# A change to a kernel

A Trainium2 kernel in raw Bass. Each change is traced through the code before it is run; then its result is given, and at the end why.

## The inputs

From the reference program:

~~~python
D_MODEL = 1024
BATCH = 1
SEQ = 512
DEPTH = 1
CHUNK = 64
N_META = 16
Q_BLOCK = 128
HEAD_DIM = 64
N_HEADS_FOX = 8
N_HEADS_SB = 8
WIDTH_FOX = N_HEADS_FOX * HEAD_DIM
WIDTH_SB = N_HEADS_SB * HEAD_DIM
D_FF = 2816
CONV_WIDTH = 3
EPS = 1e-6
SPLIT_SIZES = (WIDTH_FOX, WIDTH_FOX, WIDTH_FOX, N_HEADS_FOX,
               WIDTH_SB, WIDTH_SB, WIDTH_SB, D_MODEL, D_MODEL)
PROJ_WIDTH = sum(SPLIT_SIZES)
SPLIT_POINTS = tuple(sum(SPLIT_SIZES[:i + 1]) for i in range(len(SPLIT_SIZES) - 1))
PLE_DIM = 256
GLA_HEADS = 4
GLA_DK = 128
GLA_DV = 256
GLA_LOWRANK = 16
GLA_TAU = 16.0
GLA_CHUNK = 64
DSA_HEADS = 8
DSA_LATENT = 128
IDX_HEADS = 8
IDX_DIM = 64
TOPK_MAX = 256
REL_BUCKETS = 32
REL_MAX_DIST = 128
IN_SIZES = (
    GLA_HEADS * GLA_DK,
    GLA_HEADS * GLA_DK,
    GLA_HEADS * GLA_DV,
    GLA_HEADS * GLA_DV,
    GLA_LOWRANK,
    DSA_HEADS * DSA_LATENT,
    DSA_LATENT,
    IDX_HEADS * IDX_DIM,
    IDX_DIM,
    IDX_HEADS,
    2 * D_MODEL,
)
def setup_inputs(seed=0):
    out = dict(first_inputs(seed))
    for name, value in second_inputs(seed + 1).items():
        if name != "x":
            out[name + "_2"] = value
    return out
def setup_inputs(seed=0):
    import zlib
    import numpy as np
    out = dict(_drawn_inputs(seed))
    spreads = {}
    factors = {'conv_b': 3.174,
     'ffn1_norm_2': 4.269,
     'mix_norm_2': 2.676,
     'gla_alpha_b_2': 7.122,
     'gla_out_norm_2': 6.235,
     'ckv_norm_2': 8.0,
     'ffn2_norm_2': 5.075,
     'ple_norm_2': 8.0}
    for name, (base, spread) in spreads.items():
        noise = np.random.default_rng([zlib.crc32(name.encode()), seed]).standard_normal(out[name].shape)
        drawn = base * np.exp(spread * noise) if base else spread * noise
        out[name] = __import__('jax').numpy.asarray(drawn.astype(out[name].dtype))
    for name, factor in factors.items():
        out[name] = (out[name] * factor).astype(out[name].dtype)
    return out
~~~

## The kernel

This version passes the check below. Parts that the changes do not touch are left out, as marked.

~~~python
import math
from contextlib import ExitStack
import numpy as np
import concourse.bass as bass
from concourse import mybir
F32 = mybir.dt.float32
F32R = mybir.dt.float32r
I32 = mybir.dt.int32
ALU = mybir.AluOpType
ACT = mybir.ActivationFunctionType
AX = mybir.AxisListType
P = 128
D = 1024
KC = D // P
META = 16
SEQ = 512
# ... lines 17 to 19 left out
OLD = P - META
TN = T1 - SKIP
HALF = 256
XROW = 576
X_FROM = 8
BANK = 512
FF = 2816
FC = FF // P
EPS = 1e-6
# ... lines 29 to 34 stand in the diff
U_VB = U_QKB + 4
U_GATES = U_VB + 2
U_O = U_GATES + 8
U_WOUT = U_O + 4
U_UP = U_WOUT + 4
U_DOWN = U_UP + FC
U_END1 = U_DOWN + FC // 2
U_PLEP = U_END1
U_F1I = U_PLEP + 1
U_F1O = U_F1I + FC
U_GQK = U_F1O + FC // 2
U_GV = U_GQK + 4
# ... lines 47 to 54 left out
U_MIXO = U_DSAO + 4
U_F2I = U_MIXO + 4
U_F2O = U_F2I + FC
U_PLEG = U_F2O + FC // 2
U_END = U_PLEG + 4
(G_PRE, G_MIX, G_FFN, G_POST, G_F1, G_MIX2, G_GLA, G_F2, G_PLE, G_FIN) = range(0, 80, 8)
# ... lines 61 to 67 left out
C_N = C_BF + 3
class Count:
    def __init__(self, eng, sem):
        self.eng, self.sem, self.n, self.turn = eng, sem, 0, 0
    def up(self, ins):
        ins.then_inc(self.sem, 1)
        self.n += 1
        return self.n
    def wait(self, value=None):
        self.eng.wait_ge(self.sem, self.turn + (self.n if value is None else value))
    def enter(self, turns_done, per_turn):
        self.first, self.per = self.n, per_turn
        self.turn = turns_done * per_turn
    def leave(self, turns):
        assert self.n == self.first + self.per
        self.n, self.turn = self.first + self.per * turns, 0
# ... lines 84 to 91 left out
def down_units(w):
    v = w.reshape(w.shape[0] // (2 * P), 2, P, D).transpose(0, 2, 1, 3)
    return [np.ascontiguousarray(v).reshape(-1, P, UT * P)]
# ... lines 95 to 99 left out
def pairs_up(w):
    starts = []
# ... lines 102 to 107 stand in the diff
    w = v["w_in"][0]
    units = std_units(w, run_of(0, 8)) + row_units(w, 1024)
    units += std_units(w, run_of(1544, 8)) + row_units(w, 2568)
    units += std_units(w, run_of(3080, 16))
    fw = w[:, 1536:1544].reshape(KC, P, 8).transpose(1, 0, 2).reshape(P, KC * 8)
    tokens = np.concatenate([v["meta_tokens"], v["x"][0]])
    h0 = tokens.T.reshape(KC, P, T1).transpose(1, 0, 2).reshape(P, KC * T1)
    h0 = np.concatenate([columns(v["norm_gains"][0][0]), np.zeros((P, HG - KC), np.float32), h0], axis=1)
# ... lines 116 to 122 stand in the diff
    narrow = [w[:, 4112:4240], w[:, 4752:4824], decay, np.zeros((D, 8), np.float32), decay, decay]
    aw = np.zeros((P, BANK), np.float32)
    stacked = np.zeros((P, 2), np.float32)
# ... lines 126 to 131 left out
    units += std_units(w, run_of(4824, 8))
    units += std_units(v["gla_w_out_2"][0], run_of(0, 8))
    units += std_units(w, run_of(4240, 4)) + std_units(w, run_of(3088, 8))
# ... lines 135 to 141 stand in the diff
    g = v["norm_gains"][0]
    bf = np.zeros((P, 1), np.float32)
# ... lines 144 to 146 left out
    cvec = np.concatenate([columns(a) for a in gains] + [columns(v["ckv_norm_2"][0]), columns(v["gla_alpha_b_2"][0])]
                          + [columns(v["conv_w"][0][t]) for t in range(3)] + [columns(v["conv_b"][0]), bf, stacked],
                          axis=1)
# ... lines 150 to 152 left out
    return {"wstream": stream, "h0": h0, "fw": fw, "cvec": cvec,
            "alpha_w": aw, "rel_bias": v["rel_bias_2"],
            "p2": np.ascontiguousarray(v["p_2"][0, 0].T.reshape(2, P, SEQ).transpose(1, 0, 2)),
            "ident_c": ident, "masks_c": masks, "gmask_c": gmask, "onehot_c": onehot}
def build(nc, wstream, h0, fw, cvec, alpha_w, rel_bias, p2, ident_c, masks_c, gmask_c, onehot_c, out):
# ... lines 158 to 164 stand in the diff
        place = {"at": 16512}
        def at(name, shape, dt=F32, offset=None):
            size = int(np.prod(shape[1:])) * 4
            if offset is None:
                offset = place["at"]
                place["at"] += (size + 31) // 32 * 32
            return nc.alloc_sbuf_tensor_at(name, list(shape), dt, offset=offset)
# ... lines 172 to 177 stand in the diff
        x_loads = [(0, 1), (1, 2), (2, 3), (3, 5), (5, KC)]
        x_at = place["at"]
# ... lines 180 to 183 left out
        arena = place["at"]
# ... lines 185 to 188 left out
        cv = at("cv", [P, C_N])
        per = at("per", [P, 48])
# ... lines 191 to 194 left out
        temp = place["at"]
# ... lines 196 to 212 left out
        def bank(i, n=1):
            return ps[:, i * BANK:(i + n) * BANK]
# ... lines 215 to 238 left out
        fox_pt = [at(f"fox_pt{i}", [P, BANK], offset=att + 16 * T1 + 2048 * i) for i in range(2)]
# ... lines 240 to 246 left out
        sb_l = [at(f"sb_l{i}", [P, BANK], offset=att + 2048 * i) for i in range(2)]
# ... lines 248 to 251 left out
        sb_a = [at(f"sb_a{i}", [P, BANK], offset=att + 16 * T1 + 2048 * i) for i in range(2)]
# ... lines 253 to 260 left out
        x2hi = at("x2hi", [P, KC, SEQ], F32R, offset=x_at)
        x2lo = at("x2lo", [P, KC, SEQ], F32R, offset=x_at + 4 * KC * SEQ)
# ... lines 263 to 272 left out
            return nt[0:2] if hd % 2 else sq[0:2]
        def sum_place(T):
# ... lines 275 to 282 stand in the diff
        first_up = at("first_up", [P, 4, TN], offset=arena + 4 * FC * SEQ + 24576)
        sqa1 = at("sqa1", [P, KC, TN], offset=arena + 4 * FC * SEQ + 4096)
        fold = at("fold", [P, SEQ], offset=temp + 12672)
# ... lines 286 to 288 left out
        xr_hi = at("xr_hi", [P, KC, SEQ], F32R, offset=arena + 16384)
        xr_lo = at("xr_lo", [P, KC, SEQ], F32R, offset=arena + 49152)
# ... lines 291 to 350 left out
        scratch = nc.dram_tensor("bias_rows", (8, 640), F32)
# ... lines 352 to 369 left out
        SBI = [None]
# ... lines 371 to 454 left out
        QUARTERED = [0, 1, U_QKB, U_VB + 1, U_GATES, U_UP + 1, U_UP + 2, U_PLEP, U_F1I, U_F1I + 1, U_F1I + 2, U_PLEG + 3]
# ... lines 456 to 487 left out
        EARLY, LATE = slice(0, HALF), slice(HALF, SEQ)
# ... lines 489 to 492 left out
        def pair(ap):
            return ap.rearrange("p (c n) -> p c n", c=2)
        def norm_places(n):
            T, at_ = NORMS[n]
# ... lines 497 to 501 left out
        NORMS = [(T1, 2), (TN, 2 * up0), (TN, 2 * (1 - up0)), (SEQ, 2 * (1 - f1)), (SEQ, 2 * (1 - f1) + 1),
                 (SEQ, 6), (SEQ, 2 * (1 - f2) + 1), (SEQ, 6)]
        LAST_BY_PE = [1, 3]
        FOLDED = [2, 4, 5, 6, 7]
        RAW = {4: 2 * KC, 5: 3 * KC, 6: 5 * KC, 7: 6 * KC}
# ... lines 507 to 519 left out
        def hview(k):
            return h[:, k, META:T1]
        block = ctx.enter_context(nc.Block())
        @block.sync
        def _(sp):
# ... lines 525 to 545 left out
        def _(pool):
            def low_part(b, q, w=BANK):
                cols = slice(q * w, (q + 1) * w)
                return nc.gpsimd.tensor_tensor(wlo[b][:, cols], raw[b][:, cols], whi[b][:, cols].bitcast(F32),
                                               ALU.subtract)
# ... lines 551 to 557 left out
            for q in range(4):
                if q < 3:
                    pool.wait_ge(sig("hi_first"), 3 + q + 1)
                    low_part(1, q).then_inc(sig("lo_first"), 1)
                else:
                    pool.wait_ge(sig("hi_done"), 2)
                    low_part(1, q).then_inc(sig("lo_done"), 1)
            def low_parts(u, w):
                n = BANK // w
                for q in range(4):
                    if u in HI_FIRST and q < 3:
                        pool.wait_ge(sig("hi_first"), 3 * HI_FIRST.index(u) + q + 1)
                    elif q == 0 or u in HI_FIRST:
                        pool.wait_ge(sig("hi_done"), u + 1)
# ... lines 572 to 577 left out
            def low_pairs(first, last):
                with pool.Fori(first, last) as i:
                    for b in range(2):
                        pool.wait_ge(sig("hi_done"), i * 2 + (b + 1))
# ... lines 582 to 591 stand in the diff
                    if u == U_UP + 1:
                        for part, (a, z) in enumerate(MIX_PARTS):
                            pool.wait_ge(sig("norm_mean"), part + 1)
# ... lines 595 to 597 left out
                    if u == U_UP + 1:
                        pool.wait_ge(sig("hi_first"), 3 * HI_FIRST.index(u) + 1)
                        low_part(u % 2, 0).then_inc(sig("lo_first"), 1)
# ... lines 601 to 607 left out
                    if u == U_F1I:
                        pool.wait_ge(sig("hi_done"), u + 1)
                        for _, q in FIRST_LOW[0:2]:
                            low_part(0, q).then_inc(sig("lo_first"), 1)
                        pool.wait_ge(sig("hi_first"), 3 * HI_FIRST.index(u + 1) + 1)
                        low_part(1, 0).then_inc(sig("lo_first"), 1)
                    elif u != U_F1I + 1:
                        if u == U_F1I + 2:
                            pool.wait_ge(sig("lo_done"), u)
# ... lines 617 to 623 stand in the diff
                cols = slice(2 * part, 2 * part + 2)
                nc.gpsimd.tensor_tensor(out_root[:, cols], out_mean[:, cols], half_col.to_broadcast([P, 2]), ALU.pow
                                        ).then_inc(sig("root_out"), 1)
        @block.scalar
        def _(act):
            step = Count(act, sig("act_step"))
            norms, roots = [1], [1]
            def weights_hi(b, pair, first=False):
                act.wait_ge(sig(f"raw_ready{b}"), pair * 16 + 16 * b)
                if not first:
                    act.wait_ge(sig("unit_done"), pair * 2 + (b - 1))
                nc.scalar.copy(whi[b][:], raw[b][:]).then_inc(sig("hi_done"), 1)
            def hi_of(u):
                if u < n_units:
                    weights_hi(u % 2, u // 2, u < 2)
# ... lines 639 to 668 left out
            def squares(view, T, wait_source, late):
# ... lines 670 to 682 left out
                total, _ = norm_places(n)
# ... lines 684 to 887 left out
            def hidden_act(i, first, unit0, done, func):
                b = unit0 % 2
                weights_hi(b, i + ((unit0 - b) // 2 + 1))
                act.wait_ge(sig("gate_ready"), i + (done + 1))
                if not first:
                    act.wait_ge(sig("prod"), i + done)
                return func(i)
            def conv_gate(i):
                nc.scalar.activation(cg[:], cg[:], ACT.Gelu_apprx_tanh).then_inc(sig("gate_act"), 1)
            def hidden_hi(i, unit0, done):
                b = (unit0 + 1) % 2
                weights_hi(b, i + ((unit0 + 1 - b) // 2 + 1))
                act.wait_ge(sig("prod"), i + (done + 1))
                nc.scalar.copy(hhi[:, bass.ds(i * 2, 2), :], cvl[:]).then_inc(sig("hid_hi"), 1)
# ... lines 902 to 973 left out
            def swiglu(unit0, layer, n):
                done = layer * (FC // 2)
                def silu(i):
                    nc.scalar.activation(gact[:], cg[:], ACT.Silu).then_inc(sig("gate_act"), 1)
                if layer == 1:
                    for q in range(4):
                        hi_piece(unit0 + 2, q)
                    store_ple(1)
                    hi_of(unit0 + 3)
                    store_ple(2)
                    folded_root(n)
                else:
                    hi_of(unit0 + 2)
                    folded_root(n)
# ... lines 988 to 1000 stand in the diff
            nc.scalar.preload_act_table_set("natural_log_exp_and_others")
            raw_x(G_MIX2, "down_evac", lambda k: KC + k + 1, range(6), xh=xr_hi, squared=sqa2)
# ... lines 1003 to 1278 left out
        def _(dve):
# ... lines 1280 to 1282 left out
            def add_square(n, k):
                T, _ = NORMS[n]
# ... lines 1285 to 1299 left out
            def refined(total, share, done=None, to=None):
                n = roots[0]
                roots[0] += 1
                T = total.shape[-1]
# ... lines 1304 to 1327 left out
            def raw_low(gain, k, base, view=hview, xh=x2hi, xl=x2lo):
                T = view(k).shape[-1]
                dve.wait_ge(sig("xhi_ready"), base + k + 1)
                vec.scalar_tensor_tensor(out=xl[:, k, 0:T], in0=view(k), scalar=cv[:, gain + k:gain + k + 1],
                                         in1=xh[:, k, 0:T].bitcast(F32), op0=ALU.mult, op1=ALU.subtract
                                         ).then_inc(sig("x_ready"), 1)
# ... lines 1334 to 1347 left out
            def by_fold(dst, src):
                scale = fold[:].rearrange("p (a n) -> p a n", a=1).to_broadcast([P, 2, SEQ])
                return vec.tensor_tensor(dst, pair(src), scale, ALU.mult)
# ... lines 1351 to 1538 left out
                        vec.tensor_scalar(p_, p_, fox_c[:, 2, col:col + 1], None, ALU.mult).then_inc(sig("fox_norm"), 1)
# ... lines 1540 to 1569 left out
                    vec.tensor_tensor(corner_p[:], z, corner_l[:, T1 - 1::-1], ALU.subtract).then_inc(sig("sb_sp"), 1)
# ... lines 1571 to 1742 left out
                vec.tensor_tensor(cvl[:], cvl[:], cg[:], ALU.mult).then_inc(sig("prod"), 1)
# ... lines 1744 to 1773 left out
            def weights_low(k):
                if k in LATER_LOW:
                    u, q = LATER_LOW[k]
                    cols = slice(q * BANK, (q + 1) * BANK)
                    if k == 4:
                        dve.wait_ge(sig("lo_first"), LO_ORDER.index(FIRST_LOW[2]) + 1)
                    if u == U_F1I + 1 and q < 3:
                        dve.wait_ge(sig("hi_first"), 3 * HI_FIRST.index(u) + q + 1)
                    else:
                        dve.wait_ge(sig("hi_done"), u + 1)
                    vec.tensor_tensor(wlo[u % 2][:, cols], raw[u % 2][:, cols], whi[u % 2][:, cols].bitcast(F32),
                                      ALU.subtract).then_inc(sig("lo_first" if q < 3 else "lo_done"), 1)
# ... lines 1786 to 1815 stand in the diff
                    else:
                        dve.wait_ge(sig("unit_done"), unit0 + FC + FC // 2)
                    vec.scalar_tensor_tensor(out=hview(m), in0=bank(m), scalar=0.5, in1=hview(m),
                                             op0=ALU.mult, op1=ALU.add).then_inc(sig("down_evac"), 1)
                    if m >= 1:
# ... lines 1821 to 1827 stand in the diff
                dve.wait_ge(sig("unit_done"), u + 1)
                if u > U_GQK:
# ... lines 1830 to 1854 left out
            at_ = 2 * (U_GQK % 2) * BANK
# ... lines 1856 to 2082 left out
            for c in range(4):
# ... lines 2084 to 2094 left out
                vec.tensor_tensor(tc_[:], tc_[:], g1[:, 2 * c:2 * c + 2, :], ALU.add).then_inc(sig("my_ready"), 1)
                dve.wait_ge(sig("my_hi"), c + 1)
                vec.tensor_tensor(myl[:, 2 * c:2 * c + 2, :], tc_[:], myh[:, 2 * c:2 * c + 2, :].bitcast(F32),
                                  ALU.subtract).then_inc(sig("my_lo"), 1)
            for c in range(4):
# ... lines 2100 to 2102 left out
                vec.tensor_tensor(hc, hc, pair(bank(2 * (u % 2), 2)), ALU.add).then_inc(sig("evac2"), 1)
                dve.wait_ge(sig("evac2"), u - U_GQK + 1)
                for k in (2 * c, 2 * c + 1):
# ... lines 2106 to 2112 stand in the diff
                dve.wait_ge(sig("pg_evac"), KC + n + 1)
                for k in chunks:
                    step.up(vec.tensor_tensor(sgp[:, k, :], sgp[:, k, :], ple[:, k, :], ALU.mult))
                    step.wait()
                    vec.tensor_tensor(hview(k), hview(k), sgp[:, k, :], ALU.add).then_inc(sig("ple_added"), 1)
# ... lines 2118 to 2193 left out
        def _(pe):
            mm = nc.tensor.matmul
            norms = [1]
            def tile_products(slot, tile, places, xh, xl, first, last):
                cols = slice(tile * P, (tile + 1) * P)
                for p_, (w, xx) in enumerate(((whi, xh), (whi, xl), (wlo, xh))):
                    for dst, tok in places:
                        ins = mm(dst, w[slot][:, cols], xx(tok), start=first and p_ == 0, stop=last and p_ == 2,
                                 skip_group_check=True)
                return ins
            def places_of(b, c, T):
                if T == TN:
                    r = regions[:, 2 * b + c, :]
                    return [(r[:, LO:BANK], slice(0, HALF)), (r[:, BANK:LO + TN], slice(HALF, TN))]
                return [(bank(2 * b + c), slice(0, SEQ))]
# ... lines 2209 to 2213 left out
            def unit(b, T, xh, xl, x_base=None, chunks=2, x_sig="x_ready", to=None, sums=None, x_step=1, quarters=None,
                     sums_at=4):
                order = [(c, k) for c in range(chunks) for k in range(KC)]
                if x_base is not None:
                    order = [(c, k) for k in range(KC) for c in range(2)]
                for c, k in order:
                    if quarters is not None and c == 0 and k % 2 == 0:
                        low_ready(quarters, k // 2)
                    if sums is not None and (c, k) == (0, sums_at):
                        sums()
                    if x_base is not None and c == 0:
                        pe.wait_ge(sig(x_sig), x_base + x_step * k + 1)
                    ins = tile_products(b, 2 * k + c, places_of(b if to is None else to, c, T),
                                        lambda tok: xh[:, k, tok], lambda tok: xl[:, k, tok],
                                        k == 0, k == KC - 1)
                ins.then_inc(sig("unit_done"), 1)
            def norm():
                n = norms[0]
                norms[0] += 1
                T, _ = NORMS[n]
# ... lines 2234 to 2456 left out
            for n in range(SB_STEPS):
# ... lines 2458 to 2524 left out
                if m >= 0:
# ... lines 2526 to 2530 left out
                    else:
                        for q, (head, i, _) in enumerate(SBI[m]):
                            col = 0 if q == 0 else BANK - P * (i + 1)
                            for b in range(i + 1):
                                for x in range(2):
                                    vc = slice(64 * (head + x), 64 * (head + x) + 64)
                                    ins = mm(dst[rows_of(x), P * q:P * q + P], vb[:, b, vc],
                                             sb_a[x][:, col + b * P:col + (b + 1) * P], start=(b == 0), stop=(b == i),
                                             skip_group_check=True)
# ... lines 2540 to 2602 left out
            def raw_pair(unit0, x_base, order, T, xh, xl, to):
                b, seen = unit0 % 2, set()
                for q, k in order:
# ... lines 2606 to 2608 left out
                    elif ("unit", q) not in seen:
                        pe.wait_ge(sig("lo_done"), unit0 + q + 1)
# ... lines 2611 to 2613 left out
                    for c in range(2):
                        ins = tile_products((b + q) % 2, 2 * k + c, places_of(to + q, c, T), lambda tok: xh[:, k, tok],
                                            lambda tok: xl[:, k, tok], k == 0, k == KC - 1)
# ... lines 2617 to 2628 stand in the diff
                        if freed is not None:
                            pe.wait_ge(sig(freed), count)
                        for kk in range(2):
                            row = j * 2 + kk
                            ins = tile_products(b, kk * KC + m, [(bank(m), slice(0, SEQ))],
                                                lambda tok: hid_row(hhi, row, tok), lambda tok: hid_row(hlo, row, tok),
                                                first and kk == 0, last and kk == 1)
                        if last and m < KC - 1:
# ... lines 2637 to 2648 stand in the diff
                    j = FC // 2 - rest + q
                    if q == rest - 1:
                        pe.wait_ge(sig("hid_lo"), pairs)
                    pe.wait_ge(sig("lo_done"), unit0 + j + 1)
                    two((unit0 + j) % 2, j, False, j == FC // 2 - 1).then_inc(sig("unit_done"), 1)
            def hid_row(t, row, tok):
                if isinstance(row, int):
                    return t[:, row, tok]
                return t[:, bass.ds(row, 1), tok].rearrange("p a n -> p (a n)")
            def first_high(q, half):
                for c in range(2):
                    dst, tok = places_of(q, c, TN)[half]
                    mm(dst, whi[(U_UP + q) % 2][:, c * P:(c + 1) * P], fhi[:, 0, tok], start=True, stop=False,
                       skip_group_check=True)
            def first_low(q):
                for c in range(2):
                    for w, xx in ((whi, flo), (wlo, fhi)):
                        for dst, tok in places_of(q, c, TN):
                            mm(dst, w[(U_UP + q) % 2][:, c * P:(c + 1) * P], xx[:, 0, tok], start=False, stop=False,
                               skip_group_check=True)
# ... lines 2669 to 2672 left out
            pe.wait_ge(sig("hi_first"), 3 * HI_FIRST.index(U_UP + 1) + 1)
# ... lines 2674 to 2715 left out
                                        lambda tok: phi[:, kk, tok], lambda tok: plo[:, kk, tok], kk == 0, kk == 1)
                ins.then_inc(sig("ple_done" if m < KC - 1 else "unit_done"), 1)
# ... lines 2718 to 2744 stand in the diff
            swiglu(U_F1I, 1, after_ple)
            def units(u0, n, xh, xl, x_base=None, x_sig="x_ready", x_step=1):
                def one(b, i, wait_out, base=None):
                    pe.wait_ge(sig("lo_done"), i + (u0 + 1))
                    if wait_out:
                        pe.wait_ge(sig("evac2"), i + (u0 - 1 - U_GQK))
                    unit(b, SEQ, xh, xl, base, x_sig=x_sig, x_step=x_step)
# ... lines 2752 to 2771 left out
            for u in range(U_GV, U_SPC):
                half, first = (u - U_GV) // 2, (u - U_GV) % 2 == 0
# ... lines 2774 to 2777 left out
                for j in range(4):
                    for k in range(4):
                        tok, cols = slice(j * P, (j + 1) * P), slice(k * BANK, (k + 1) * BANK)
                        for p_, (xx, ww) in enumerate(((x2hi, whi), (x2lo, whi), (x2hi, wlo))):
                            ins = mm(gv_bank(half, j), xx[:, k if first else k + 4, tok], ww[u % 2][:, cols],
                                     start=(first and k == 0 and p_ == 0), stop=(not first and k == 3 and p_ == 2),
                                     skip_group_check=True)
# ... lines 2785 to 3087 left out
    return np.eye(P, dtype=np.float32), masks.astype(np.float32), packed, onehot
# ... lines 3089 to 3107 left out
~~~

## The check

Each version is built for the chip and then run in the instruction-level simulator with its race detector on. The run must end, and the outputs must be finite and agree with the reference within bounds. A version can fail by a data race, a semaphore race, a deadlock, NaN or inf, wrong values, a read of memory that it has not written, or a refusal by the build. The simulator fills memory that was never written with NaN and refuses most reads of bytes that still belong to an earlier tile.

## Change 1, to the kernel above

~~~diff
--- before.py
+++ after.py
@@ -29,6 +29,7 @@
 NEG = -1e30
 UT = 16
 HG, HBASE = 16, 128
+SEVEN_FROM = 3
 U_QKA = 0
 U_VA = U_QKA + 4
 U_QKB = U_VA + 2
@@ -102,6 +103,13 @@
     for i in range(0, FC, 2):
         starts += [P * i, P * i + P, FF + P * i, FF + P * i + P]
     return std_units(w, starts)
+def seven_units(w):
+    units = pairs_up(w)
+    for i in range(2 * SEVEN_FROM, FC, 2):
+        v = units[i].reshape(P, KC, 2, P)
+        quarters = [v[:, 0:4, 0], v[:, 4:8, 0], v[:, 4:8, 1], v[:, 0:4, 1]]
+        units[i] = np.ascontiguousarray(np.concatenate(quarters, axis=1)).reshape(1, P, UT * P)
+    return units
 def columns(v):
     return np.asarray(v).reshape(-1, P).T
 def layout(v):
@@ -116,7 +124,7 @@
     units += std_units(np.concatenate([v["w_o_fox"][0], v["w_o_sb"][0]]), run_of(0, 8))
     units += std_units(v["w_out"][0], run_of(0, 8))
     units += pairs_up(v["w_up"][0]) + down_units(v["w_down"][0]) + chunk_pairs(v["ple_w_proj_2"][0])
-    units += pairs_up(v["ffn1_w_in_2"][0]) + down_units(v["ffn1_w_out_2"][0])
+    units += seven_units(v["ffn1_w_in_2"][0]) + down_units(v["ffn1_w_out_2"][0])
     w = v["mix_w_in_2"][0]
     units += std_units(w, run_of(0, 8)) + row_units(w, 1024) + row_units(w, 1536)
     decay = w[:, 3072:3088]
@@ -135,7 +143,7 @@
     units += std_units(w, run_of(5848, 8))
     units += std_units(v["dsa_w_out_2"][0], run_of(0, 8))
     units += std_units(v["mix_w_out_2"][0], run_of(0, 8))
-    units += pairs_up(v["ffn2_w_in_2"][0]) + down_units(v["ffn2_w_out_2"][0])
+    units += seven_units(v["ffn2_w_in_2"][0]) + down_units(v["ffn2_w_out_2"][0])
     units += std_units(v["ple_w_gate_2"][0], run_of(0, 8))
     stream = np.concatenate(units)
     assert stream.shape[0] == U_END
@@ -158,7 +166,18 @@
     n_units = wstream.shape[0]
     with ExitStack() as ctx:
         signals = {}
+        SEVENS = FC // 2 - SEVEN_FROM
+        LATER = {"chunk_free": ("fox_s", 33, 7), "xn_ready": ("fox_max", 33, 8), "xn_hi": ("fox_exp", 33, 8),
+                 "xn_lo": ("fox_norm", 33, 8), "t_sum": ("fox_pt", 34, 4), "t_hi": ("fox_t", 33, 4),
+                 "t_lo": ("sb_a", 23, 4), "s_sum": ("sb_abs", 21, 4 * SEVENS), "a_hi": ("sb_acc", 21, SEVENS),
+                 "s_low": ("sb_l", 21, 3 * SEVENS), "part_done": ("sb_sp", 21, 3 * SEVENS),
+                 "p1_read": ("sb_sum", 16, SEVENS)}
+        def since(name, layer):
+            _, old, per = LATER[name]
+            return old + per * (layer - 1)
         def sig(name):
+            if name in LATER:
+                name = LATER[name][0]
             if name not in signals:
                 signals[name] = ctx.enter_context(nc.semaphore(name))
             return signals[name]
@@ -172,6 +191,7 @@
         raw = [at(f"raw{b}", [P, UT * P]) for b in range(2)]
         whi = [at(f"whi{b}", [P, UT * P], F32R) for b in range(2)]
         wlo = [at(f"wlo{b}", [P, UT * P], F32R) for b in range(2)]
+        ssum = at("ssum", [P, 4 * BANK], offset=place["at"] - 8 * UT * P)
         h_all = at("h_all", [P, HBASE + KC * T1])
         hg = h_all[:, HBASE - HG:]
         h = h_all[:, HBASE:].rearrange("p (k t) -> p k t", t=T1)
@@ -275,8 +295,19 @@
             return sq_sum1[:] if T == TN else sq_sum[:, 0:T]
         hhi = at("hhi", [P, FC, SEQ], F32R, offset=arena)
         hlo = at("hlo", [P, FC, SEQ], F32R, offset=arena + 4 * FC * SEQ)
+        hid = at("hid", [P, FC, SEQ], offset=arena + 4 * FC * SEQ)
+        xn = at("xn", [P, KC, SEQ], offset=arena)
+        thi = at("thi", [P, 4, 4, HALF], F32R, offset=arena)
+        tsum = at("tsum", [P, 4, 4, HALF], offset=arena + 16384)
+        tlo = at("tlo", [P, 4, 4, HALF], F32R, offset=arena + 16384)
+        sxh = at("sxh", [P, 3 * BANK], F32R, offset=arena + 32768)
+        sxl = at("sxl", [P, 3 * BANK], F32R, offset=arena + 38912)
+        wsum = at("wsum", [P, HALF], offset=temp + 8224)
+        vsum = at("vsum", [P, 2, HALF], offset=temp + 8224 + 4 * HALF)
+        psum1 = at("psum1", [P, HALF], offset=temp + 8224 + 12 * HALF)
         cg = at("cg", [P, 2, SEQ], offset=temp)
         gact = at("gact", [P, 2, SEQ], offset=temp + 4096)
+        cgf, gactf = (t[:].rearrange("p a n -> p (a n)") for t in (cg, gact))
         cvl = at("cvl", [P, 2, SEQ], offset=temp + 8224)
         up = at("up", [P, 2, TN], offset=temp + 4096)
         fold1 = at("fold1", [P, TN], offset=temp + 12672)
@@ -582,10 +613,36 @@
                         for q in range(3):
                             low_part(b, q)
                         low_part(b, 3).then_inc(sig("lo_done"), 1)
+            def low_sevens(unit0, layer):
+                first = unit0 // 2 + SEVEN_FROM
+                with pool.Fori(first, first + SEVENS) as i:
+                    pool.wait_ge(sig("a_hi"), i + (since("a_hi", layer) + 1 - first))
+                    for q in range(3):
+                        cols = slice(q * BANK, (q + 1) * BANK)
+                        nc.gpsimd.tensor_tensor(sxl[:, cols], raw[0][:, cols], sxh[:, cols].bitcast(F32), ALU.subtract)
+                    pool.wait_ge(sig("hi_done"), i * 2 + 1)
+                    cols = slice(3 * BANK, 4 * BANK)
+                    nc.gpsimd.tensor_tensor(wlo[0][:, cols], ssum[:, cols], whi[0][:, cols].bitcast(F32), ALU.subtract
+                                            ).then_inc(sig("lo_done"), 1)
+                    pool.wait_ge(sig("hi_done"), i * 2 + 2)
+                    for q in range(3):
+                        low_part(1, q)
+                    low_part(1, 3).then_inc(sig("lo_done"), 1)
+            def low_range(first, last):
+                at_ = first
+                for unit0, layer in ((U_F1I, 1), (U_F2I, 2)):
+                    sevens = unit0 // 2 + SEVEN_FROM
+                    if first <= sevens < last:
+                        if at_ < sevens:
+                            low_pairs(at_, sevens)
+                        low_sevens(unit0, layer)
+                        at_ = sevens + SEVENS
+                if at_ < last:
+                    low_pairs(at_, last)
             pair0 = 1
             for i in sorted({u // 2 for u in PIECE}):
                 if pair0 < i:
-                    low_pairs(pair0, i)
+                    low_range(pair0, i)
                 if 2 * i == n_units - 1:
                     break
                 for u in (2 * i, 2 * i + 1):
@@ -617,7 +674,7 @@
                         low_parts(u, PIECE.get(u, BANK))
                 pair0 = i + 1
             if pair0 < n_units // 2:
-                low_pairs(pair0, n_units // 2)
+                low_range(pair0, n_units // 2)
             low_parts(n_units - 1, PIECE[n_units - 1])
             for part in range(2):
                 pool.wait_ge(sig("mean_out"), part + 1)
@@ -988,13 +1045,60 @@
                     hi_of(unit0 + 3)
                 if layer == 1:
                     store_ple(3)
-                act.wait_ge(sig("gate_ready"), done + 1)
+                ready = FC // 2 + 10 * (layer - 1)
+                def plain_hi(i):
+                    b = unit0 % 2
+                    act.wait_ge(sig("raw_ready0"), (i + (unit0 // 2 + 1)) * 16)
+                    act.wait_ge(sig("unit_done"), i * 2 + (unit0 + 1))
+                    nc.scalar.copy(sxh[:], raw[b][:, 0:3 * BANK]).then_inc(sig("a_hi"), 1)
+                def sums_hi(i):
+                    act.wait_ge(sig("s_sum"), i * 4 + (since("s_sum", layer) - 4 * SEVEN_FROM + 8))
+                    nc.scalar.copy(whi[0][:], ssum[:]).then_inc(sig("hi_done"), 1)
+                def silu_first(i):
+                    act.wait_ge(sig("prod"), i + done)
+                    nc.scalar.activation(gactf[:, 0:HALF], bank(0)[:, 0:HALF], ACT.Silu)
+                def silu_rest(i):
+                    act.wait_ge(sig("gate_ready"), i + ready)
+                    nc.scalar.activation(gactf[:, HALF:], cgf[:, HALF:], ACT.Silu).then_inc(sig("gate_act"), 1)
+                def hidden_high(i):
+                    act.wait_ge(sig("prod"), done + i + 1)
+                    nc.scalar.copy(hhi[:, 2 * i:2 * i + 2, :], hid[:, 2 * i:2 * i + 2, :]).then_inc(sig("hid_hi"), 1)
+                act.wait_ge(sig("gate_ready"), ready + 1)
                 silu(0)
+                hi_of(unit0 + 4)
+                for k in range(KC):
+                    act.wait_ge(sig("xn_ready"), since("xn_ready", layer) + k + 1)
+                    if k < KC - 1:
+                        act.wait_ge(sig("chunk_free"), since("chunk_free", layer) + k + 1)
+                    else:
+                        act.wait_ge(sig("unit_done"), unit0 + 4)
+                    nc.scalar.copy(x2hi[:, k, :], xn[:, k, :]).then_inc(sig("xn_hi"), 1)
+                hi_of(unit0 + 5)
+                act.wait_ge(sig("gate_ready"), ready + 2)
                 act.wait_ge(sig("prod"), done + 1)
-                nc.scalar.copy(hhi[:, 0:2, :], cvl[:]).then_inc(sig("hid_hi"), 1)
-                with act.Fori(1, FC // 2) as i:
-                    hidden_act(i, False, unit0, done, silu)
-                    hidden_hi(i, unit0, done)
+                silu(1)
+                act.wait_ge(sig("t_sum"), since("t_sum", layer) + 4)
+                for t in range(4):
+                    nc.scalar.copy(thi[:, t], tsum[:, t]).then_inc(sig("t_hi"), 1)
+                plain_hi(2)
+                act.wait_ge(sig("prod"), done + 2)
+                nc.scalar.activation(gact[:], pair(bank(0, 2)), ACT.Silu).then_inc(sig("gate_act"), 1)
+                sums_hi(2)
+                hi_of(unit0 + 7)
+                with act.Fori(SEVEN_FROM, FC // 2 - 1) as i:
+                    plain_hi(i)
+                    silu_first(i)
+                    sums_hi(i)
+                    silu_rest(i)
+                    weights_hi(1, i + (unit0 // 2 + 1))
+                hi_of(unit0 + FC)
+                silu_first(FC // 2 - 1)
+                silu_rest(FC // 2 - 1)
+                for i in range(5):
+                    hidden_high(i)
+                hi_of(unit0 + FC + 1)
+                for i in range(5, FC // 2):
+                    hidden_high(i)
                 for u in range(unit0 + FC, unit0 + FC + FC // 2 - 1):
                     hi_of(u + 2)
             swiglu(U_F1I, 1, 4)
@@ -1786,30 +1890,113 @@
             add_normed(G_POST, SEQ, META, KC, mix, low_after_ple, weights_low)
             folded_sums(4)
             folded_norm(4, fold)
-            def swiglu(unit0, layer, after_down):
-                done = layer * (FC // 2)
-                def one(i, first):
-                    gate, value = (2, 3) if first else (unit0 % 2, 1 - unit0 % 2)
+            def swiglu(unit0, layer, gain, after_down):
+                done, vals = layer * (FC // 2), FC // 2 + 2 * (layer - 1)
+                add = vec.tensor_tensor
+                def folded_gate(i):
+                    dve.wait_ge(sig("unit_done"), 2 * i + unit0 + 1)
+                    if i:
+                        dve.wait_ge(sig("gate_act"), i + done)
+                    by_fold(cg[:], bank(0 if i else 4, 2)).then_inc(sig("gate_ready"), 1)
+                def folded_value(i):
+                    dve.wait_ge(sig("unit_done"), 2 * i + unit0 + 2)
+                    dve.wait_ge(sig("prod"), i + done)
+                    by_fold(cvl[:], bank(2 if i else 6, 2)).then_inc(sig("val_ready"), 1)
+                def folded_product(i):
+                    dve.wait_ge(sig("val_ready"), vals + i + 1)
+                    dve.wait_ge(sig("gate_act"), i + (done + 1))
+                    vec.tensor_tensor(hid[:, 2 * i:2 * i + 2, :], cvl[:], gact[:], ALU.mult).then_inc(sig("prod"), 1)
+                def product(i):
+                    dve.wait_ge(sig("unit_done"), i * 2 + (unit0 + 2))
+                    dve.wait_ge(sig("gate_act"), i + (done + 1))
+                    vec.tensor_tensor(hid[:, bass.ds(i * 2, 2), :], pair(bank(2, 2)), gact[:], ALU.mult
+                                      ).then_inc(sig("prod"), 1)
+                def t_low(t):
+                    dve.wait_ge(sig("t_hi"), since("t_hi", layer) + t + 1)
+                    vec.tensor_tensor(tlo[:, t], tsum[:, t], thi[:, t].bitcast(F32), ALU.subtract
+                                      ).then_inc(sig("t_lo"), 1)
+                def weight_sums(i):
+                    a11, a12, a22, a21 = [raw[0][:, q * BANK:(q + 1) * BANK] for q in range(4)]
+                    s1, s2, s3, s4 = [ssum[:, q * BANK:(q + 1) * BANK] for q in range(4)]
+                    summed = since("s_sum", layer) - 4 * SEVEN_FROM + 4
+                    dve.wait_ge(sig("raw_ready0"), (i + (unit0 // 2 + 1)) * 16)
                     dve.wait_ge(sig("unit_done"), i * 2 + (unit0 + 1))
-                    if not first:
-                        dve.wait_ge(sig("gate_act"), i + done)
-                    by_fold(cg[:], bank(2 * gate, 2)).then_inc(sig("gate_ready"), 1)
-                    dve.wait_ge(sig("unit_done"), i * 2 + (unit0 + 2))
-                    dve.wait_ge(sig("hid_lo"), i + done)
-                    by_fold(cvl[:], bank(2 * value, 2)).then_inc(sig("val_ready"), 1)
-                    dve.wait_ge(sig("val_ready"), i + (done + 1))
-                    dve.wait_ge(sig("gate_act"), i + (done + 1))
-                    vec.tensor_tensor(cvl[:], cvl[:], gact[:], ALU.mult).then_inc(sig("prod"), 1)
-                    dve.wait_ge(sig("prod"), i + (done + 1))
-                    dve.wait_ge(sig("hid_hi"), i + (done + 1))
-                    vec.tensor_tensor(hlo[:, bass.ds(i * 2, 2), :], cvl[:],
-                                      hhi[:, bass.ds(i * 2, 2), :].bitcast(F32), ALU.subtract
+                    add(s1, a21, a22, ALU.add).then_inc(sig("s_sum"), 1)
+                    add(s3, a11, a21, ALU.subtract).then_inc(sig("s_sum"), 1)
+                    dve.wait_ge(sig("s_sum"), i * 4 + (summed + 1))
+                    add(s2, s1, a11, ALU.subtract).then_inc(sig("s_sum"), 1)
+                    dve.wait_ge(sig("s_sum"), i * 4 + (summed + 3))
+                    add(s4, a12, s2, ALU.subtract).then_inc(sig("s_sum"), 1)
+                def weight_lows(i):
+                    dve.wait_ge(sig("hi_done"), i * 2 + (unit0 + 3))
+                    for q in range(3):
+                        cols = slice(q * BANK, (q + 1) * BANK)
+                        vec.tensor_tensor(wlo[0][:, cols], ssum[:, cols], whi[0][:, cols].bitcast(F32), ALU.subtract
+                                          ).then_inc(sig("s_low"), 1)
+                def gate_of_parts(i):
+                    parts = since("part_done", layer) - 3 * SEVEN_FROM
+                    dve.wait_ge(sig("part_done"), i * 3 + (parts + 1))
+                    vec.tensor_copy(psum1[:], bank(0)[:, 0:HALF]).then_inc(sig("p1_read"), 1)
+                    dve.wait_ge(sig("p1_read"), i + (since("p1_read", layer) - SEVEN_FROM + 1))
+                    step.up(add(wsum[:], bank(5)[:, 0:HALF], psum1[:], ALU.add))
+                    dve.wait_ge(sig("part_done"), i * 3 + (parts + 2))
+                    step.wait()
+                    twice = wsum[:].rearrange("p (a n) -> p a n", a=1).to_broadcast([P, 2, HALF])
+                    step.up(add(vsum[:], pair(bank(1)), twice, ALU.add))
+                    dve.wait_ge(sig("gate_act"), i + done)
+                    step.wait()
+                    step.up(add(cgf[:, 3 * HALF:], bank(1)[:, HALF:], vsum[:, 0], ALU.add))
+                    dve.wait_ge(sig("part_done"), i * 3 + (parts + 3))
+                    add(pair(cgf[:, HALF:3 * HALF]), pair(bank(4)), vsum[:], ALU.add).then_inc(sig("gate_ready"), 1)
+                def hidden_low(i):
+                    dve.wait_ge(sig("hid_hi"), done + i + 1)
+                    rows = slice(2 * i, 2 * i + 2)
+                    vec.tensor_tensor(hlo[:, rows, :], hid[:, rows, :], hhi[:, rows, :].bitcast(F32), ALU.subtract
                                       ).then_inc(sig("hid_lo"), 1)
-                one(0, True)
+                folded_gate(0)
+                folded_value(0)
+                folded_product(0)
+                for k in range(KC):
+                    vec.scalar_tensor_tensor(out=xn[:, k, :], in0=hview(k), scalar=cv[:, gain + k:gain + k + 1],
+                                             in1=fold[:], op0=ALU.mult, op1=ALU.mult).then_inc(sig("xn_ready"), 1)
+                folded_gate(1)
+                for k in range(KC):
+                    dve.wait_ge(sig("xn_hi"), since("xn_hi", layer) + k + 1)
+                    vec.tensor_tensor(x2lo[:, k, :], xn[:, k, :], x2hi[:, k, :].bitcast(F32), ALU.subtract
+                                      ).then_inc(sig("xn_lo"), 1)
                 if layer == 1:
                     dve.wait_ge(sig("p_in"), 5 * 16)
-                with dve.Fori(1, FC // 2) as i:
-                    one(i, False)
+                folded_value(1)
+                b11, b12 = xn[:, 0:4, 0:HALF], xn[:, 0:4, HALF:]
+                b21, b22 = xn[:, 4:8, 0:HALF], xn[:, 4:8, HALF:]
+                t1, t2, t3, t4 = [tsum[:, t] for t in range(4)]
+                add(t1, b12, b11, ALU.subtract).then_inc(sig("t_sum"), 1)
+                add(t3, b22, b12, ALU.subtract).then_inc(sig("t_sum"), 1)
+                dve.wait_ge(sig("t_sum"), since("t_sum", layer) + 1)
+                add(t2, b22, t1, ALU.subtract).then_inc(sig("t_sum"), 1)
+                dve.wait_ge(sig("t_sum"), since("t_sum", layer) + 3)
+                add(t4, b21, t2, ALU.subtract).then_inc(sig("t_sum"), 1)
+                folded_product(1)
+                t_low(0)
+                t_low(1)
+                weight_sums(2)
+                t_low(2)
+                t_low(3)
+                weight_lows(2)
+                product(2)
+                with dve.Fori(SEVEN_FROM, FC // 2 - 1) as i:
+                    step.enter(i - SEVEN_FROM, 3)
+                    gate_of_parts(i)
+                    weight_sums(i)
+                    weight_lows(i)
+                    product(i)
+                step.leave(SEVENS - 1)
+                gate_of_parts(FC // 2 - 1)
+                for i in range(5):
+                    hidden_low(i)
+                product(FC // 2 - 1)
+                for i in range(5, FC // 2):
+                    hidden_low(i)
                 for m in range(KC):
                     if m < KC - 1:
                         dve.wait_ge(sig("down_done"), (KC - 1) * layer + m + 1)
@@ -1821,7 +2008,7 @@
                         after_down(m - 1)
                 after_down(KC - 1)
                 dve.wait_ge(sig("down_evac"), KC * (layer + 1))
-            swiglu(U_F1I, 1, lambda k: raw_low(G_MIX2, k, RAW[5], xh=xr_hi, xl=xr_lo))
+            swiglu(U_F1I, 1, G_F1, lambda k: raw_low(G_MIX2, k, RAW[5], xh=xr_hi, xl=xr_lo))
             folded_sums(5)
             folded_norm(5, fold)
             def out_of(u, dst, scale=None, src=None, last=True):
@@ -2106,7 +2293,7 @@
                     raw_low(G_F2, k, RAW[6])
             folded_sums(6)
             folded_norm(6, fold)
-            swiglu(U_F2I, 2, lambda k: raw_low(G_PLE, k, RAW[7]))
+            swiglu(U_F2I, 2, G_F2, lambda k: raw_low(G_PLE, k, RAW[7]))
             folded_sums(7)
             folded_norm(7, fold)
             def add_ple(n, chunks):
@@ -2617,12 +2804,11 @@
                     if k == KC - 1:
                         ins.then_inc(sig("unit_done"), 1)
             def down(unit0, layer):
-                pairs, up_b = (layer + 1) * (FC // 2), (unit0 - FC) % 2
+                pairs, done = (layer + 1) * (FC // 2), layer * (FC // 2)
                 if layer == 0:
                     free = [(range(0, 4), "up_gate", pairs - 1), (range(4, 8), "up_value", pairs - 1)]
                 else:
-                    free = [(range(4, 8), "hid_hi", pairs - 1), (range(2 * up_b, 2 * up_b + 2), "gate_ready", pairs),
-                            (range(2 - 2 * up_b, 4 - 2 * up_b), "val_ready", pairs)]
+                    free = [(range(6, 8), None, 0), ((0, 1, 4, 5), "gate_act", pairs), (range(2, 4), "prod", pairs)]
                 all_free = [(range(KC), None, 0)]
                 def two(b, j, first, last):
                     for m, freed, count in [(m, f, e) for banks, f, e in (free if first else all_free) for m in banks]:
@@ -2637,12 +2823,14 @@
                             ins.then_inc(sig("down_done"), 1)
                     return ins
                 b0 = unit0 % 2
-                pe.wait_ge(sig("hid_lo"), pairs - 1)
+                pe.wait_ge(sig("hid_lo"), done + 1 if layer else pairs - 1)
                 pe.wait_ge(sig("lo_done"), unit0 + 1)
                 two(b0, 0, True, False).then_inc(sig("unit_done"), 1)
                 with pe.Fori(0, (FC // 2 - 2) // 2) as i:
                     for b in range(2):
                         pe.wait_ge(sig("lo_done"), i * 2 + (unit0 + 2 + b))
+                        if layer:
+                            pe.wait_ge(sig("hid_lo"), i * 2 + (done + 2 + b))
                         two((b0 + 1 + b) % 2, i * 2 + (1 + b), False, False).then_inc(sig("unit_done"), 1)
                 rest = FC // 2 - 1 - 2 * ((FC // 2 - 2) // 2)
                 for q in range(rest):
@@ -2718,27 +2906,72 @@
             pe.wait_ge(sig("pg_evac"), 5)
             def swiglu(unit0, layer, order):
                 done, b = layer * (FC // 2), unit0 % 2
-                def units_of_pair(i, after):
-                    first = None if after or unit0 + 2 not in QUARTERED else unit0 + 2
-                    if first is None:
-                        pe.wait_ge(sig("lo_done"), i * 2 + (unit0 + 1))
-                    if after:
-                        pe.wait_ge(sig("gate_ready"), i + done)
-                    unit(b, SEQ, x2hi, x2lo, quarters=first, sums=None if first is None else norm)
+                ready, vals = FC // 2 + 10 * (layer - 1), FC // 2 + 2 * (layer - 1)
+                def by_chunks(u, before):
+                    for k in range(KC):
+                        if before:
+                            pe.wait_ge(sig("xn_lo"), since("xn_lo", layer) + k + 1)
+                        for c in range(2):
+                            ins = tile_products(u % 2, 2 * k + c, places_of(u % 2, c, SEQ), lambda tok: x2hi[:, k, tok],
+                                                lambda tok: x2lo[:, k, tok], k == 0, k == KC - 1)
+                        if k == KC - 1:
+                            ins.then_inc(sig("unit_done"), 1)
+                        elif not before:
+                            ins.then_inc(sig("chunk_free"), 1)
+                def product(weights, q, tokens, dst, more=False, last=True):
+                    (w_hi, w_lo), (x_hi, x_lo) = weights, tokens
+                    for k in range(4):
+                        cols = slice(q * BANK + k * P, q * BANK + (k + 1) * P)
+                        for p_, (w, x) in enumerate(((w_hi, x_hi), (w_hi, x_lo), (w_lo, x_hi))):
+                            ins = mm(dst, w[:, cols], x(k), start=not more and k == 0 and p_ == 0,
+                                     stop=last and k == 3 and p_ == 2, skip_group_check=True)
+                    return ins
+                def block_of(rows, half):
+                    tok = slice(half * HALF, (half + 1) * HALF)
+                    return [lambda k, x=x: x[:, 4 * rows + k, tok] for x in (x2hi, x2lo)]
+                def sum_of(t):
+                    return [lambda k, x=x: x[:, t - 1, k, :] for x in (thi, tlo)]
+                def seven(i):
+                    plain, sums = (sxh, sxl), (whi[0], wlo[0])
+                    a11, a12, a22 = range(3)
+                    s1, s2, s3, s4 = range(4)
+                    pe.wait_ge(sig("lo_done"), i * 2 + (unit0 + 1))
+                    pe.wait_ge(sig("s_low"), i * 3 + (since("s_low", layer) - 3 * SEVEN_FROM + 3))
+                    pe.wait_ge(sig("gate_act"), i + done)
+                    product(sums, s4, block_of(1, 1), bank(4)[:, 0:HALF])
+                    product(plain, a11, block_of(0, 0), bank(0)[:, 0:HALF], last=False)
+                    product(sums, s2, sum_of(2), bank(5)[:, 0:HALF]).then_inc(sig("part_done"), 1)
+                    product(sums, s1, sum_of(1), bank(1)[:, 0:HALF])
+                    product(sums, s3, sum_of(3), bank(1)[:, HALF:]).then_inc(sig("part_done"), 1)
+                    product(plain, a22, sum_of(4), bank(4)[:, HALF:]).then_inc(sig("part_done"), 1)
+                    pe.wait_ge(sig("p1_read"), i + (since("p1_read", layer) - SEVEN_FROM + 1))
+                    product(plain, a12, block_of(1, 0), bank(0)[:, 0:HALF], more=True).then_inc(sig("unit_done"), 1)
+                def value(i):
                     pe.wait_ge(sig("lo_done"), i * 2 + (unit0 + 2))
-                    if after:
-                        pe.wait_ge(sig("val_ready"), i + done)
-                    else:
-                        pe.wait_ge(sig("fold_ready"), FOLDED.index(2 + 2 * layer) + 1)
-                    unit(1 - b, SEQ, x2hi, x2lo)
+                    pe.wait_ge(sig("prod"), i + done)
+                    unit(1, SEQ, x2hi, x2lo)
                 raw_pair(unit0, RAW[2 + 2 * layer], order, SEQ, x2hi, x2lo, 2)
                 if layer == 1:
                     pe.wait_ge(sig("pg_evac"), KC)
                 if unit0 + 2 not in QUARTERED:
                     norm()
-                units_of_pair(1, False)
-                with pe.Fori(2, FC // 2) as i:
-                    units_of_pair(i, True)
+                first = unit0 + 2 if unit0 + 2 in QUARTERED else None
+                if first is None:
+                    pe.wait_ge(sig("lo_done"), unit0 + 3)
+                unit(b, SEQ, x2hi, x2lo, quarters=first, sums=None if first is None else norm)
+                pe.wait_ge(sig("lo_done"), unit0 + 4)
+                pe.wait_ge(sig("fold_ready"), FOLDED.index(2 + 2 * layer) + 1)
+                by_chunks(unit0 + 3, False)
+                pe.wait_ge(sig("lo_done"), unit0 + 5)
+                pe.wait_ge(sig("gate_ready"), ready + 2)
+                by_chunks(unit0 + 4, True)
+                pe.wait_ge(sig("lo_done"), unit0 + 6)
+                pe.wait_ge(sig("val_ready"), vals + 2)
+                unit(1 - b, SEQ, x2hi, x2lo)
+                pe.wait_ge(sig("t_lo"), since("t_lo", layer) + 4)
+                with pe.Fori(SEVEN_FROM, FC // 2) as i:
+                    seven(i)
+                    value(i)
                 down(unit0 + FC, layer)
             after_ple = [(0, 0), (0, 1), (1, 0), (1, 1), (0, 2), (0, 3), (0, 4), (0, 5), (1, 2), (1, 3)]
             after_ple += [(0, 6), (0, 7), (1, 4), (1, 5), (1, 6), (1, 7)]
~~~

### Trace

1. Hunks in order.
- `SEVEN_FROM = 3`; with FC = 22 there are 11 pairs and SEVENS = 8.
- `seven_units` repacks even units 6..20 of the two FFN inputs as quarters A11, A12, A22, A21.
- `LATER`/`since` put twelve new names on old semaphores.
- `ssum` is placed 8*UT*P bytes back.
- `hid`, `xn`, `thi`, `tsum`, `tlo`, `sxh`, `sxl` go into arena; `wsum`, `vsum`, `psum1` into temp.
- GpSimd gets `low_sevens` and `low_range`.
- ScalarE and VectorE `swiglu` are rewritten, with hidden halves split late.
- PE `down` changes its free list and `hid_lo` waits.
- PE `swiglu` uses banks 0, 1, 4, 5 for the gate by seven products and 2, 3 for the value.

2. Parity. Several new bodies fix slot 0 for the gate. U_PLEP = 61, so U_F1I = 62. From U_GQK = 95, the unit lists add 4, 4, 1, 4, 4, 4, 2, 4, then 4, 4, 4, giving U_F2I = 134. Both are even, so `whi[0]`, `raw[0]` and `unit(1, ...)` name the right slots.

3. Is the algebra right? S1 = A21+A22, S2 = S1-A11, S3 = A11-A21, S4 = A12-S2; T1 = B12-B11, T2 = B22-T1, T3 = B22-B12, and t4 = B21-T2. With U = A11B11 + S2T2: C11 = A11B11 + A12B21, C12 = U + S1T1 + S4B22, C21 = U + S3T3 + A22·t4, C22 = U + S1T1 + S3T3. Code: `vsum[0]` = U + bank 1 low, `vsum[1]` = U + bank 1 high; cgf[3H:] = bank 1 high + vsum[0] = C22; cgf[H:3H] = bank 4 pair + vsum = C12, C21. The flat order of cg is C11, C12, C21, C22, which matches [c, token]. The packing `v[:, 0:4, 0], v[:, 4:8, 0], v[:, 4:8, 1], v[:, 0:4, 1]` agrees with both unpackings. `std_units` must return one array per unit; its lines are left out.

4. Do starts inside one bank destroy sums? The Trainium skill's PSUM page says a first matmul clears written-bits over the whole bank. In bank 4, S4·B22 is finished before A22·t4 starts in the other half; bank 1 likewise. Bank 0 holds an open sum (`last=False`), and no start falls in bank 0 before `more=True` adds A12·B21. The data of finished halves stays.

5. Bank traffic in a middle trip, i = 5.
- VectorE reads bank 0 after part 1; PE adds there only after `p1_read`, whose value is since+3.
- Bank 5 is read after part 1 and bank 1 after part 2, while PE is on banks 1 and 4 respectively; bank 4 is read after part 3, while PE is on bank 0.
- ScalarE reads bank 0 in `silu_first` with no wait of its own on the product. `plain_hi(i)` just before waits `i * 2 + (unit0 + 1)`, the increment on A12·B21; for the last pair `hi_of(unit0 + FC)` waits unit0+21. Closed.
- `seven(6)` waits gate_act 6+done, set by `silu_rest(5)`, which is behind `silu_first(5)` in ScalarE's FIFO and behind all the VectorE reads.
- Each VectorE instruction has only one PSUM input.

6. Counts.
- gate_ready: pairs 0, 1 and 3..10 give 10 per layer; `ready` = 11, then 21; `silu_rest(10)` waits ready+10.
- val_ready: 2 per layer. gate_act and prod: 11.
- s_sum at i = 2: 8 + since - 12 + 4 = since, so +1 and +3 name s1 and s2; ScalarE waits since+4.
- s_low at i = 3: since+3; at i = 10: since+24.
- a_hi covers i = 2..9, eight.
- Step: three ups per trip, seven trips, `leave(SEVENS - 1)`.

7. Are the base constants (33, 34, 23, 21, 16) the final counts of the old semaphores? The increment loops are left out, so this cannot be derived. `sb_sp` was raised by VectorE and `part_done` is raised by PE. All old increments precede by the long dependency chain, so two engines' increments cannot meet one wait.

8. `ssum`: the two `wlo` take 16384 bytes, and 8*2048 = 16384, so `ssum` is exactly `wlo[0]`. `weight_sums(i)` overwrites it after unit_done of unit0+2i, the last reader. ScalarE copies it to `whi[0]`; then VectorE reduces quarters 0..2 in place and GpSimd quarter 3, each after hi_done unit0+2i+3. PE waits both `lo_done` and `s_low`. The `raw[0]` reads by ScalarE, VectorE and GpSimd all precede the lo_done of that unit; the loader's wait is left out.

9. Arena overlaps. `xn` and `thi` share bytes 0..16383; `tsum`/`tlo` take 16384..32767; `sxh`, `sxl` fill 32768..45055, ending exactly at `hid`. Can `thi` overwrite `xn` early? ScalarE waits t_sum since+4, after every VectorE read of `xn`, and VectorE raises t_sum behind its xn_hi waits, so ScalarE's own reads are complete too. `hidden_high(0..4)` writes bytes 0..20479, over `thi` and part of `tlo`. `silu_rest(10)` before it needs part 3 of the last seven, after which PE reads no `thi` or `tlo` in this layer. Rows 10 and up follow `hi_of(unit0 + FC + 1)`, which waits unit_done unit0+22. Closed.

10. `xn` in layer 1 is written before `p_in` reaches 80. Formerly rows 2 and up of hhi came after that wait. Does a store still read arena 4096..16383? The places of the stored buffer are left out. `hid` rows 2 and up and `tsum` remain behind the wait. This stays an unseen placement, not a shown fault.

11. x2 replacement. `x2hi[:, k]` waits `chunk_free` k+1 from unit0+3, or unit_done unit0+4 for k = 7; `x2lo` waits xn_hi; PE's unit0+4 waits xn_lo per chunk. `xn` is h·gain·fold, so pair 2 and later need no fold, and `silu` for pair 2 reads banks 0 and 1 after `plain_hi(2)` waited unit0+5. Consistent.

12. Deadlock, first trip i = 3. PE's seven needs s_low from `weight_lows(2)`, which needs `sums_hi(2)`, behind the silu of pair 2, which needs prod done+2 from `folded_product(1)`, earlier on VectorE. VectorE trip: parts, sums (unit0+7), lows (hi_done unit0+9), product. ScalarE trip: plain, first silu (prod done+3 from `product(2)`), sums, rest. Each precedes its need. At the tail `hidden_low(0..4)` needs `hidden_high(0..4)`, which does not need `product(10)`, and `product(10)` follows. No cycle.

13. `down`: banks 6 and 7 were last read in pair 0; 0, 1, 4, 5 wait gate_act pairs; 2, 3 wait prod pairs. `hid_lo` for pair j is waited as done+j+1 in the loop, the last at pairs. `hlo` is `hid` rewritten in place after hid_hi.

14. Forecast: no printed line fails. The riskiest access is `hidden_high` over `thi`/`tlo`, closed by `act.wait_ge(sig("gate_ready"), i + ready)` resting on the third `part_done`. What remains is the unseen store buffer under `xn` (a race) and the unseen base counts. A pass is the likelier result.

Verdict before the run: it passes the check (chance of passing: 75 in 100).

### Result

The version failed with a data race.

~~~text
RaceCondition: Single-core race (core 0)
READ(hlo_143) without proper synchronization with prior op WRITE(hlo_143) which is DVE instruction #803, but this READ is only synchronized with DVE instructions through #802.
Prior Instruction I-4396 : DVE TensorTensor wait:S[hid_hi]>=21 out=[dt.float32r@hlo_143_set+9216:[[11264, 128], [1, 1024]]] in=[dt.float32@hid_144_set+9216:[[11264, 128], [1, 1024]], dt.float32@hhi_142_set+9216:[[11264, 128], [1, 1024]]] op=AluOpType.subtract  update:S[hid_lo]++1
Current Instruction I-11248 :  PE Matmult out=[dt.float32@ps_set:[[4096, 128], [1, 512]]] in=[dt.float32r@hlo_143_set+9216:[[11264, 128], [1, 512]], dt.float32r@whi1_52_set:[[2048, 128], [1, 128]]] start_tensor_calc=False stop_tensor_calc=False tile_size=(128, 128) tile_position=(0, 0) 
~~~

## Trying a fix

The message's READ is a matmul on PE taking `hlo` from element 9216. A row holds 512, so this is row 18, the first of pair 9. The WRITE, DVE #803, is `hidden_low(9)` of layer 1: `hid_hi` >= 21 is done + 9 + 1 with done = 11. PE is ordered only through #802. In `down`, the change lowered the opening `hid_lo` wait from pairs - 1 = 21 to done + 1 = 12. The loop covers j = 1 to 8, ending at done + 9 = 20. With rest = 2, j = 9 and j = 10 follow, and only q == rest - 1, j = 10, waits. Step 13 overlooked j = 9, formerly covered by the opening wait. Each remaining pair needs done + j + 1; placing it in the rest loop keeps the change's staggered start. The other `hid_lo` waits match their pairs.

~~~diff
--- before.py
+++ after.py
@@ -2836,6 +2836,6 @@
                 for q in range(rest):
                     j = FC // 2 - rest + q
-                    if q == rest - 1:
-                        pe.wait_ge(sig("hid_lo"), pairs)
+                    if layer or q == rest - 1:
+                        pe.wait_ge(sig("hid_lo"), done + j + 1)
                     pe.wait_ge(sig("lo_done"), unit0 + j + 1)
                     two((unit0 + j) % 2, j, False, j == FC // 2 - 1).then_inc(sig("unit_done"), 1)
~~~

For layer 1, j = 9 now waits 21 and j = 10 waits 22; for layer 2 the values are 32 and 33. In layer 0 only j = 10 waits, for 11, as before. `hidden_low` never waits on `down`, so no cycle arises, and VectorE raises `hid_lo` in order. The remaining risk is a second fault that the stop in layer 1 hid: buffers of left-out lines under the arena in layer 2, base counts, or the final values. Chance of passing: 83 in 100.

The patched version passed the check.

The run confirms that the tail product j = 9 lacked a `hid_lo` wait that reaches its own pair, and that no second fault stops the check in the layers after it; the patched version was not run on a chip. The patch cures the fault and adds no order beyond each pair's own need. Layer 0 keeps its waits, and nothing of the change is given up. The pass covers the whole change at once and proves none of its other hunks alone.

## Why change 1 failed

The Trainium skill's architecture page gives the rule: engines run in parallel and synchronize only through semaphores. The `lo_done` wait of the product j = 9 in `down` orders GpSimd's weight split, not VectorE's hidden split. Before the change, the opening wait for `pairs - 1` covered every pair but the last. A chip is exposed too, since `hid` and `hlo` share bytes and an early read takes the unsplit value; whether timing would hide this is not run.

The trace in hindsight. Step 13 went wrong: "`hid_lo` for pair j is waited as done+j+1 in the loop, the last at pairs." It assumed that the loop and the last wait cover every pair, and did not count the trips. Evaluating `rest` would have shown one tail product outside both.

Step 14's "no printed line fails" falls with it. The base constants left open in step 7 and the store buffer left open in step 10 raised nothing in the patched version, which keeps both.

To carry over. When one up-front wait is replaced by waits inside a loop, list the semaphore value for every index, including the peeled tail after the loop. Check that each tail read still has a wait that reaches its own producer.
